# A change to a kernel

A Trainium2 kernel in raw Bass. Each change is traced through the code before it is run; then its result is given, and at the end why.

## The inputs

From the reference program:

~~~python
D_MODEL = 1024
BATCH = 1
SEQ = 256
DEPTH = 2
CHUNK = 64
N_A_LAYERS = DEPTH // 2
N_B_LAYERS = DEPTH - N_A_LAYERS
HEAD_DIM = 64
SB_HEADS = D_MODEL // HEAD_DIM
SB_BLOCK = 128
SW_Q_HEADS = D_MODEL // HEAD_DIM
SW_KV_HEADS = max(1, SW_Q_HEADS // 8)
SW_WINDOW = 128
SW_WINDOW_CHUNKS = SW_WINDOW // CHUNK
ROPE_THETA = 10000.0
N_GROUPS = 4
EXPERTS_PER_GROUP = 8
TOP_K_IN_GROUP = 2
EXPERT_FF = D_MODEL // 2
RMS_EPS = 1e-6
NEG_INF = -1e30
kernel_name = "yoco_stickbreak_swa_sink_hmoe"
_drawn_inputs = setup_inputs
def setup_inputs(seed: int = 0) -> dict:
    key = jax.random.key(seed)
    ks = jax.random.split(key, 20)
    f32 = jnp.float32
    D, NA, NB, L = D_MODEL, N_A_LAYERS, N_B_LAYERS, DEPTH
    G, Eg, F = N_GROUPS, EXPERTS_PER_GROUP, EXPERT_FF
    def nrm(k, shape, scale):
        return jax.random.normal(k, shape, f32) * scale
    def gain(k, shape):
        return 1.0 + 0.02 * jax.random.normal(k, shape, f32)
    sb_w = SB_HEADS * HEAD_DIM
    q_w = SW_Q_HEADS * HEAD_DIM
    kv_w = 2 * SW_KV_HEADS * HEAD_DIM
    return {
        "x": jax.random.normal(ks[0], (BATCH, SEQ, D), f32),
        "a_norm": gain(ks[1], (NA, D)),
        "a_w_qkv": nrm(ks[2], (NA, D, 3 * sb_w), D ** -0.5),
        "a_w_o": nrm(ks[3], (NA, sb_w, D), sb_w ** -0.5),
        "kv_norm": gain(ks[4], (D,)),
        "kv_w": nrm(ks[5], (D, kv_w), D ** -0.5),
        "b_norm": gain(ks[6], (NB, D)),
        "b_w_q": nrm(ks[7], (NB, D, q_w), D ** -0.5),
        "b_sinks": nrm(ks[8], (NB, SW_Q_HEADS), 0.5),
        "b_w_o": nrm(ks[9], (NB, q_w, D), q_w ** -0.5),
        "ffn_norm": gain(ks[10], (L, D)),
        "moe_w_group": nrm(ks[11], (L, D, G), D ** -0.5),
        "moe_b_group": nrm(ks[12], (L, G), 0.01),
        "moe_w_router": nrm(ks[13], (L, D, G, Eg), D ** -0.5),
        "moe_b_router": nrm(ks[14], (L, G, Eg), 0.01),
        "moe_w_gate": nrm(ks[15], (L, G, Eg, D, F), D ** -0.5),
        "moe_w_up": nrm(ks[16], (L, G, Eg, D, F), D ** -0.5),
        "moe_w_down": nrm(ks[17], (L, G, Eg, F, D), F ** -0.5),
        "final_norm": gain(ks[18], (D,)),
    }
def setup_inputs(seed=0):
    import zlib
    import numpy as np
    out = dict(_drawn_inputs(seed))
    spreads = {}
    factors = {'kv_norm': 3.284,
     'b_norm': 7.267,
     'b_sinks': 8.0,
     'moe_b_router': 3.561,
     'final_norm': 2.909}
    for name, (base, spread) in spreads.items():
        noise = np.random.default_rng([zlib.crc32(name.encode()), seed]).standard_normal(out[name].shape)
        drawn = base * np.exp(spread * noise) if base else spread * noise
        out[name] = __import__('jax').numpy.asarray(drawn.astype(out[name].dtype))
    for name, factor in factors.items():
        out[name] = (out[name] * factor).astype(out[name].dtype)
    return out
~~~

## The kernel

This version passes the check below. Parts that the changes do not touch are left out, as marked.

~~~python
from contextlib import ExitStack
import numpy as np
import concourse.bass as bass
from concourse import mybir
F32 = mybir.dt.float32
BF16 = mybir.dt.bfloat16
I32 = mybir.dt.int32
U32 = mybir.dt.uint32
ALU = mybir.AluOpType
ACT = mybir.ActivationFunctionType
AX = mybir.AxisListType
P = 128
SEQ, D = 256, 1024
T = SEQ // P
KD = D // P
DH = 64
HEADS = D // DH
PAIRS = HEADS // 2
KVH = 2
CHUNK = 64
NCH = SEQ // CHUNK
NG, NE = 4, 8
EXP = NG * NE
NPAD = 8
NLOG = NPAD + EXP
FF = D // 2
CAP = 32
QUAD = P // CAP
RING = 12
SLOT = 4096
# ... lines 31 to 40 stand in the diff
N_GAIN = 5
A_ID = 0
A_GAIN = A_ID + P
A_REST = A_GAIN + N_GAIN * KD
# ... lines 45 to 51 stand in the diff
A_ROPE = A_TRI + N_TRI
C_COS, C_SIN, C_SINK = 0, T * DH, 2 * T * DH
N_ROPE = C_SINK + PAIRS
N_SMALL = A_ROPE + N_ROPE
# ... lines 56 to 59 left out
def bc(ap, axis, n):
    shape = list(ap.shape)
    assert shape[axis] == 1
    shape[axis] = n
    return ap.broadcast_to(shape)
def in_slots(w, cols):
    w = np.asarray(w)[..., cols]
    k = w.shape[-2] // P
    return np.moveaxis(w.reshape(w.shape[:-2] + (k, P, w.shape[-1])), -3, -2)
def attention_slots(qkv, o):
    slots = [in_slots(qkv, slice(2 * D + 512 * i, 2 * D + 512 * (i + 1))) for i in range(2)]
    for i in range(4):
        cols = np.r_[256 * i:256 * (i + 1), D + 256 * i:D + 256 * (i + 1)]
        slots.append(in_slots(qkv, cols))
    slots += [in_slots(o, slice(512 * i, 512 * (i + 1))) for i in range(2)]
    return np.stack([a.reshape(P, SLOT) for a in slots])
def window_slots(kv, q, o):
    first = np.zeros((P, SLOT), np.float32)
    first[:, 0:KD * 256] = in_slots(kv, slice(0, 256)).reshape(P, -1)
    slots = [first]
    for w in (q, o):
        slots += [in_slots(w, slice(512 * i, 512 * (i + 1))).reshape(P, SLOT) for i in range(2)]
    return np.stack(slots)
def expert_slots(gate, up, down):
    both = np.stack([in_slots(gate, slice(None)), in_slots(up, slice(None))], 3)
    both = both.reshape(NG, NE, P, 2, 2, KD // 2, FF).transpose(0, 1, 4, 2, 3, 5, 6)
    last = in_slots(down, slice(None)).reshape(NG, NE, 1, P, SLOT)
    both = both.reshape(NG, NE, 2, P, SLOT)
    return np.concatenate([both, last], 2).reshape(3 * EXP, P, SLOT)
def small_parameters(a_norm, ffn_norm, kv_norm, b_norm, w_group, w_router, b_group, b_router, sinks):
    a = np.zeros((P, N_SMALL), np.float32)
    shape_constants(a)
    for i, g in enumerate((a_norm[0], ffn_norm[0], kv_norm, b_norm[0], ffn_norm[1])):
        a[:, A_GAIN + KD * i:A_GAIN + KD * (i + 1)] = np.asarray(g).reshape(KD, P).T
    for l in range(2):
        r = np.zeros((P, KD, NLOG), np.float32)
        r[:, :, 0:NG] = in_slots(w_group[l], slice(None))
        r[:, :, NPAD:] = in_slots(np.asarray(w_router[l]).reshape(D, EXP), slice(None))
        a[:, A_ROUTER + KD * NLOG * l:A_ROUTER + KD * NLOG * (l + 1)] = r.reshape(P, KD * NLOG)
        b = a[:, A_BIAS + NLOG * l:A_BIAS + NLOG * (l + 1)]
        b[:, NG:NPAD] = -3.0e38
        b[:, 0:NG] = b_group[l]
        b[:, NPAD:] = np.asarray(b_router[l]).reshape(EXP)
    for i in range(2):
        a[DH * i:DH * (i + 1), A_ROPE + C_SINK:N_SMALL] = np.asarray(sinks[0])[i::2]
    return a
def shape_constants(a):
    row, col = np.arange(P)[:, None], np.arange(P)[None, :]
# ... lines 108 to 113 stand in the diff
        ang = (np.arange(P) + P * t).astype(np.float32)[:, None] * inv[None, :].astype(np.float32)
        cos, sin = np.cos(ang), np.sin(ang)
        a[:, A_ROPE + C_COS + DH * t:A_ROPE + C_COS + DH * (t + 1)] = np.concatenate([cos, cos], 1)
        a[:, A_ROPE + C_SIN + DH * t:A_ROPE + C_SIN + DH * (t + 1)] = np.concatenate([-sin, sin], 1)
    a[:, A_IOTA:A_IOTA + CAP] = np.arange(CAP)
    a[:, A_THR:A_THR + N_THR] = CAP * (1 + np.arange(N_THR))
def build(nc, x, x_t, small_in, w_a, w_moe0, w_b, w_moe1, final_norm, out):
    w_moe = (w_moe0, w_moe1)
    ctx = ExitStack()
    with ctx:
        def sb(name, shape, dt=F32):
            return ctx.enter_context(nc.sbuf_tensor(name, shape, dt))
        def sem(name):
            return ctx.enter_context(nc.semaphore(name))
        ring = sb("ring", [P, RING, SLOT])
        h = sb("h", [P, T, D])
        xT = sb("xT", [P, KD, SEQ])
        oT = sb("oT", [P, KD, SEQ])
        par = sb("par", [P, N_FIXED])
        sil = sb("sil", [P, 2, P])
        hT = sb("hT", [P, 2, P])
        counting = sb("counting", [P, 2, P], BF16)
# ... lines 136 to 142 stand in the diff
        expo = sb("expo", [P, 1])
        one = sb("one", [P, 1])
# ... lines 145 to 151 stand in the diff
        xg = xT[:, 0:KD // 2, :].rearrange("p k n -> p (k n)").rearrange("p (k n) -> p k n", k=KD)
        def cutter(flat, size):
            at = [0]
            def cut(n):
# ... lines 156 to 161 left out
        qT = cut(2 * SEQ).rearrange("p (b q) -> p b q", b=2)
        kT = cut(2 * SEQ).rearrange("p (b k) -> p b k", b=2)
# ... lines 164 to 175 left out
        kdup = cut(KVH * SEQ).rearrange("p (h k) -> p h k", h=KVH)
# ... lines 177 to 186 left out
        pT = xT[:, :, :].rearrange("p k n -> p (k n)").rearrange(
            "p (b m n) -> p b m n", b=2, m=PAIRS)
        flat_o = oT[:, :, :].rearrange("p k n -> p (k n)")
        cut = cutter(flat_o, KD * SEQ)
# ... lines 191 to 210 stand in the diff
        acc = ps[:, 0:4, :].rearrange("p c (t n) -> p t c n", t=T)
# ... lines 212 to 217 stand in the diff
        diag_done = sem("diag_done")
        rstd_row = sem("rstd_row")
        normed = sem("normed")
        landed = [sem(f"landed{i}") for i in range(RING)]
# ... lines 222 to 231 left out
        var_done = sem("var_done")
        rstd_done = sem("rstd_done")
# ... lines 234 to 237 left out
        vchain = sem("vchain")
# ... lines 239 to 265 left out
        max_done = sem("max_done")
        p_exp = sem("p_exp")
        p_done = sem("p_done")
        pt_psum = sem("pt_psum")
# ... lines 270 to 275 stand in the diff
        member_done = sem("member_done")
        rank_psum = sem("rank_psum")
        routed = sem("routed")
        selg_done = sem("selg_done")
        sel_done = sem("sel_done")
# ... lines 281 to 284 left out
        xg_done = sem("xg_done")
# ... lines 286 to 293 left out
        summed = sem("summed")
# ... lines 295 to 304 left out
        def wait_a(eng, i):
            eng.wait_ge(landed[A_AT[i]], 16)
        def wait_b(eng, i, its):
            b = B_AT[i]
            eng.wait_ge(landed[b], its * (16 * PER[0][b]) + 16 * (IN_A[b] + 1))
        def wait_m(eng, layer, s, its, lit):
            b = MOE_AT[layer][s]
            here = 16 * (IN_A[b] + layer * IN_B[b] + MOE_AT[layer][0:s].count(b) + 1)
            if layer == 0:
                eng.wait_ge(landed[b], lit * (16 * PER[0][b]) + here)
            else:
                eng.wait_ge(landed[b], its * (16 * PER[0][b]) + lit * (16 * PER[1][b]) + here)
        def quarters(rows, t, half):
            return rows[:, t, D // 2 * half:D // 2 * (half + 1)].rearrange("p (c n) -> p c n", c=2)
        def xt_bank(n, t):
            return 2 * t + (4 if n == 2 else 0)
        def rows_stand(eng, n, t):
            if n == 0:
                eng.wait_ge(x_in[t], 16)
            elif n % 2:
                eng.wait_ge(h_done, 4 * (n // 2) + 2 * (t + 1))
            else:
# ... lines 327 to 333 stand in the diff
                    quad(g, eng.snap(lit + before), lit)
# ... lines 335 to 340 stand in the diff
                eng.reg_mov(bound, n)
            return n
        @block.sync
        def _(sp_):
# ... lines 345 to 351 left out
            sp_.dma_start(par[:, 0:A_REST], small_in[:, 0:A_REST]).then_inc(const_in, 16)
            flat_xt = xT[:, :, :].rearrange("p k n -> p (k n)")
            for i, (k0, k1) in enumerate(FIRST_BLOCKS):
                r = slice(SEQ * k0, SEQ * k1)
                sp_.dma_start(flat_xt[:, r], x_t[:, r]).then_inc(xt_in[i], 16)
                r = slice(512 * k0, 512 * k1)
# ... lines 358 to 362 left out
            sp_.dma_start(par[:, A_REST:N_FIXED], small_in[:, A_REST:N_FIXED]).then_inc(params_in, 16)
            for i in range(2, N_A):
                load(A_AT[i], w_a[i])
            def load_layer(layer, before):
                def load_quad(g, its, lit):
                    for s in range(SLOTS_QUAD):
                        src = w_moe[layer][bass.ds(g * SLOTS_QUAD + s, 1)].rearrange("a p n -> (a p) n")
                        load(MOE_AT[layer][s], src, its, layer * RING + s + 1)
                return passes(sp_, layer, before, load_quad)
            n1 = load_layer(0, 0)
            its = sp_.snap(n1 * NQ)
# ... lines 374 to 378 left out
            n2 = load_layer(1, its)
            sp_.wait_ge(freed, sp_.snap((n1 + n2) * NQ) * SLOTS_QUAD + RING + 1)
# ... lines 381 to 388 left out
        def _(pool):
# ... lines 390 to 394 left out
            nc.gpsimd.memset(qT[:, :, :], 0.0).then_inc(zeroed, 1)
# ... lines 396 to 408 left out
            def free_experts(layer, before):
                pool.wait_ge(counted, layer + 1)
                nc.gpsimd.tensor_copy(npass[:, layer:layer + 1], cnt[:, 1:2]).then_inc(routed, 1)
# ... lines 412 to 427 left out
            nc.gpsimd.tensor_scalar(counting[:, 1, :], nones, -1.0, None, ALU.mult).then_inc(prepared, 1)
# ... lines 429 to 434 left out
            n1 = free_experts(0, 0)
# ... lines 436 to 441 left out
            for i in range(4):
                t, half = i // 2, i % 2
                pool.wait_ge(rope_dve, i + 1)
                r = q_rows[:, t, 512 * half:512 * (half + 1)]
                nc.gpsimd.tensor_tensor(r, r, ropes[:, half, :], ALU.add).then_inc(rope_done, 1)
# ... lines 447 to 459 left out
        def _(act):
            after_attention = ps[:, 5:7, :].rearrange("p b n -> p (b n)")
            def square(n, t, its=None):
                rows = h[:, t, :]
                unread = (v_rows[:, t, :], after_attention, q_rows[:, t, :], after_attention,
                          flat_x[:, t, :])[n]
                if n == 4:
                    sums_stand(act, its)
                    rows = acc[:, t, :, :]
# ... lines 469 to 486 left out
            nc.scalar.memzero(idx8[:, 0, 0, 0:1]).then_inc(y_act, 1)
# ... lines 488 to 490 left out
            def store_qt(m):
# ... lines 492 to 494 left out
                nc.scalar.activation(qT[:, m % 2, :], ps[:, 0, 0:SEQ], ACT.Copy).then_inc(qt_stored, 1)
# ... lines 496 to 517 left out
            def moe(layer, before):
# ... lines 519 to 526 left out
                def quad(g, it, lit):
                    for k in range(KD):
                        act.wait_ge(xg_psum, it * KD + (k + 1))
                        nc.scalar.activation(xg[:, k, :], ps[:, B_XG[k % 2], 0:QUAD * CAP], ACT.Copy,
                                             scale=gain[:, gi, k:k + 1]).then_inc(xg_done, 1)
                    for e in range(QUAD):
                        b = e % 2
                        if e % 2:
                            act.wait_ge(selt_psum, it * (QUAD // 2) + (e // 2 + 1))
                            nc.scalar.activation(selT.rearrange("p x t n -> p (x t n)"), ps[:, B_SEL, :],
                                                 ACT.Copy).then_inc(selt_done, 1)
                        act.wait_ge(gu_psum, it * QUAD + (e + 1))
                        nc.scalar.activation(sil[:, b, :], ps[:, B_GU, 0:P], ACT.Silu
                                             ).then_inc(silu_done, 1)
                        act.wait_ge(ht_psum, it * QUAD + (e + 1))
                        nc.scalar.activation(hT[:, b, :], ps[:, B_HT, 0:P], ACT.Copy).then_inc(ht_done, 1)
                        act.wait_ge(y_psum, it * QUAD + (e + 1))
                        nc.scalar.activation(yq, ps[:, B_Y, 0:D // 4], ACT.Copy).then_inc(y_act, 1)
                return passes(act, layer, before, quad)
            n1 = moe(0, 0)
# ... lines 547 to 555 left out
            def store_q(i):
                act.wait_ge(qt_psum, i + 1)
                t, m0 = i // 2, 4 * (i % 2)
                nc.scalar.activation(qbd[0:DH, m0:m0 + 4, :, 0, :],
                                     ps[0:DH, i, :].rearrange("p (m c q) -> p m c q", m=4, c=2),
# ... lines 561 to 589 left out
            store_q(2)
            store_q(3)
            exp_scores(2)
            exp_scores(3)
# ... lines 594 to 599 stand in the diff
        def _(dve):
            chain = [0]
            def link(ins):
                chain[0] += 1
                ins.then_inc(vchain, 1)
                dve.wait_ge(vchain, chain[0])
            def mark(ins):
                chain[0] += 1
                ins.then_inc(vchain, 1)
                return chain[0]
            V = nc.vector
            def store_transposed(n, gains):
                for t in range(T):
                    dve.wait_ge(xt_psum, T * (n - 1) + t + 1)
                    for gi, dst in gains:
                        src = ps[:, xt_bank(n, t) + 1, :].rearrange("p (k q) -> p k q", k=4)
                        d = dst[:, 4:8, P * t:P * (t + 1)]
                        if gi is None:
                            last = V.tensor_copy(d, src)
                        else:
                            last = V.tensor_tensor(d, src, bc(gain[:, gi, 4:8].unsqueeze(2), 2, P), ALU.mult)
                    last.then_inc(xt_dve, 1)
            V.memset(cnt[:, :], 0.0)
            dve.wait_ge(const_in, 16)
            for i, (k0, k1) in enumerate(FIRST_BLOCKS):
                dve.wait_ge(xt_in[i], 16)
                for k in range(k0, k1):
                    last = V.tensor_scalar(xTa[:, k, :], xT[:, k, :], gain[:, 0, k:k + 1], None, ALU.mult)
                last.then_inc(gained, 1)
            for t in range(T):
                dve.wait_ge(rstd_done, t + 1)
                V.tensor_scalar(diag[:, t, :], ident, ss[:, 2, t:t + 1], -1.0, ALU.mult, ALU.mult
                                ).then_inc(diag_done, 1)
            def store_v(i):
                t, half = i % 2, i // 2
                dve.wait_ge(v_psum, i + 1)
                V.tensor_scalar(v_rows[:, t, 512 * half:512 * (half + 1)], ps[:, 4 + i, :],
                                ss[:, 2, t:t + 1], None, ALU.mult).then_inc(v_done, 1)
# ... lines 638 to 648 left out
            for i in range(PAIRS + 3):
                if i < PAIRS:
# ... lines 651 to 653 left out
                    V.tensor_tensor(kT[:, i % 2, ::-1], ps[:, 1, 0:SEQ], bc(one[:, :], 1, SEQ), ALU.mult
                                    ).then_inc(kt_stored, 1)
                if 0 <= i - 1 < PAIRS:
                    m = i - 1
                    dve.wait_ge(leave_done, m + 1)
                    for a in range(2):
                        last = V.tensor_tensor_scan(leave[:, a, :], leave[:, a, :], first_key, 0.0,
                                                    ALU.mult, ALU.add)
                    link(last)
# ... lines 663 to 665 left out
                    for first, n in ((0, P), (P, SEQ)):
                        r = slice(first, first + n)
                        last = V.tensor_tensor(w_rows[:, :, r][:, :, ::-1], leave[:, :, r], take[:, :, r],
                                               ALU.mult)
                    last.then_inc(w_done, 1)
                if 0 <= i - 3 < PAIRS:
                    m = i - 3
                    dve.wait_ge(o_psum, m + 1)
                    V.tensor_copy(oT[:, m, :], ps[:, 6 + m % 2, 0:SEQ]).then_inc(o_done, 1)
            def add_attention(layer, i):
                r = slice(512 * (i % 2), 512 * (i % 2 + 1))
                dve.wait_ge(wo_psum, 4 * layer + i + 1)
                V.tensor_tensor(h[:, i // 2, r], h[:, i // 2, r], ps[:, WO_BANKS[layer][i], :], ALU.add
                                ).then_inc(h_done, 1)
            for i in range(4):
                add_attention(0, i)
# ... lines 682 to 687 stand in the diff
                for t in range(T):
                    last = V.scalar_tensor_tensor(out=logit[:, t, :], in0=lg[:, t, :],
                                                  scalar=ss[:, 2, t:t + 1], in1=rbias[:, layer, :],
                                                  op0=ALU.mult, op1=ALU.add)
                link(last)
                for t in range(T):
                    last = V.max(gtop8[:, t, :], logit[:, t, 0:NPAD])
                link(last)
                V.tensor_tensor(gexp[:, :, :], logit[:, :, 0:NG], spread(gtop8[:, :, 0:1], NG), ALU.subtract
                                ).then_inc(gsub_done, 1)
# ... lines 698 to 781 stand in the diff
                    last.then_inc(selw_done, 1)
                    V.tensor_scalar(rank[:, :, cols], rank[:, :, cols], float(-CAP), None, ALU.add)
                    for e in range(QUAD):
                        b = e % 2
# ... lines 786 to 792 stand in the diff
                sums_stand(dve, its)
                V.tensor_copy(quarters(h, t, 1), acc[:, t, 2:4, :]).then_inc(added[t], 1)
            store_transposed(2, [(2, xTkv), (3, xT)])
            def rope(dst, src, tmp, t, nh):
                hd = DH // 2
                for o, i, c0, c in ((dst, src, C_COS, slice(0, DH)),
                                    (tmp[:, :, 0:hd], src[:, :, hd:DH], C_SIN, slice(0, hd)),
                                    (tmp[:, :, hd:DH], src[:, :, 0:hd], C_SIN, slice(hd, DH))):
                    angles = angles_sinks[:, c0 + DH * t + c.start:c0 + DH * t + c.stop]
                    last = V.scalar_tensor_tensor(out=o, in0=i, scalar=ss[:, 2, t:t + 1],
                                                  in1=bc(angles.unsqueeze(1), 1, nh),
                                                  op0=ALU.mult, op1=ALU.mult)
                return last
            def rope_q(i):
# ... lines 807 to 809 left out
                t, half = i // 2, i % 2
                rope(*(a.rearrange("p (h d) -> p h d", h=8)
                       for a in (q_rows[:, t, 512 * half:512 * (half + 1)], ps[:, 6 + half, :],
                                 ropes[:, half, :])), t, 8).then_inc(rope_dve, 1)
            def store_q(i):
                dve.wait_ge(qt_psum, i + 1)
                t, m0 = i // 2, 4 * (i % 2)
                V.tensor_scalar(qbd[DH:P, m0:m0 + 4, :, 1, :],
                                ps[DH:P, i, :].rearrange("p (m c q) -> p m c q", m=4, c=2),
                                SCALE, None, ALU.mult).then_inc(qt_dve, 1)
# ... lines 820 to 832 left out
            def normalise(c):
# ... lines 834 to 838 left out
                V.tensor_tensor(pB[:, b, :, 0:w], pB[:, b, :, 0:w],
                                bc(sumB[:, b, :].unsqueeze(2), 2, w), ALU.mult).then_inc(p_done, 1)
# ... lines 841 to 888 left out
            for t in range(T):
# ... lines 890 to 892 left out
                for half in range(2):
                    gains = fgain[:, D // 2 * half:D // 2 * (half + 1)].rearrange("p (c n) -> p c n", c=2)
                    V.scalar_tensor_tensor(out=quarters(h, t, half), in0=acc[:, t, 2 * half:2 * half + 2, :],
                                           scalar=ss[:, 2, t:t + 1], in1=gains, op0=ALU.mult, op1=ALU.mult
                                           ).then_inc(out_done, 1)
        @block.tensor
        def _(pe):
            MM = nc.tensor.matmul
            def warm(bank, count):
                for _ in range(count):
                    MM(ps[:, bank, 2 * P:4 * P], ident, par[:, 0:2 * P], start=True, stop=True)
# ... lines 904 to 908 left out
                                                   h[:, t, P * k:P * (k + 1)], ident)
                    last.then_inc(xt_psum, 1)
            def xt_stands(n, t):
                pe.wait_ge(xt_act, T * (n - 1) + t + 1)
# ... lines 913 to 919 stand in the diff
                          start=k == 0, stop=k == KD - 1)
            for i, (k0, k1) in enumerate(FIRST_BLOCKS):
                pe.wait_ge(gained, i + 1)
                if k1 == KD:
# ... lines 924 to 926 left out
                for k in range(k0, k1):
# ... lines 928 to 932 left out
            for t in range(T):
# ... lines 934 to 936 left out
                if t == 0:
                    pe.wait_ge(tri_in, 16)
                    pe.wait_ge(diag_done, T)
                    for u in range(T):
                        last = MM(ps[:, B_ROW, P * u:P * (u + 1)], nones, diag[:, u, :], start=True, stop=True)
                    last.then_inc(rstd_row, 1)
            def project_out(layer, i, its=None, m0=0, m1=KD):
                t, half = i // 2, i % 2
                if m0 == 0 and layer == 0:
                    wait_a(pe, 6 + half)
                elif m0 == 0:
                    wait_b(pe, 3 + half, its)
                w = slot(B_AT[3 + half] if layer else A_AT[6 + half]).rearrange("p (m n) -> p m n", m=KD)
                for m in range(m0, m1):
                    last = MM(ps[:, WO_BANKS[layer][i], :], oT[:, m, P * t:P * (t + 1)], w[:, m, :],
# ... lines 952 to 954 left out
            for i in range(PAIRS + 3):
                if i < PAIRS:
# ... lines 957 to 960 left out
                    for j, stored in enumerate((qt_stored, kt_stored)):
                        if m:
                            pe.wait_ge(stored, m)
                        for k in range(KD):
                            c0 = 256 * j + P * (m % 2)
# ... lines 966 to 974 left out
                if 0 <= i - 1 < PAIRS:
# ... lines 976 to 982 left out
                    for z, r in heads:
                        MM(z[:, 0:P], qT[r, b, 0:P], kT[r, b, P:SEQ], start=True, stop=True,
                           skip_group_check=True)
                    for z, r in heads:
                        last = MM(z[:, P:3 * P], qT[r, b, P:SEQ], kT[r, b, :], start=True, stop=True,
                                  skip_group_check=True)
# ... lines 989 to 1004 left out
                if 0 <= i - 3 < PAIRS:
# ... lines 1006 to 1010 left out
                    for kt in range(2):
                        for a in range(2):
                            hd = 2 * m + a
                            last = MM(ps[DH * a:DH * (a + 1), 6 + b, P * kt:SEQ],
                                      v_rows[:, kt, DH * hd:DH * (hd + 1)],
                                      wA[:, b, a, SEQ * kt:SEQ if kt == 0 else SEQ + P],
                                      start=kt == 0, stop=kt == 1, skip_group_check=True)
# ... lines 1018 to 1025 left out
            pe.wait_ge(o_done, PAIRS)
            for i, m0 in enumerate((6, 6, 6, 0)):
                project_out(0, i, None, m0)
            def moe(layer, before):
                transpose_rows(1 + 2 * layer)
# ... lines 1031 to 1052 stand in the diff
                    for t in range(T):
                        for c in range(4):
                            r = slice(CAP * c, CAP * (c + 1))
                            last = MM(acc[:, t, c, :], selT[r, e % 2, t, :], yq[r, :], start=False,
# ... lines 1057 to 1063 stand in the diff
                                pe.wait_ge(xg_done, it * KD + (k - 1))
                            for t in range(T):
                                last = MM(ps[:, B_XG[k % 2], 0:QUAD * CAP], h[:, t, P * k:P * (k + 1)],
                                          selg[:, t, :], start=t == 0, stop=t == T - 1)
                            last.then_inc(xg_psum, 1)
                    def gate_up(e, half):
                        s = 3 * e + half
# ... lines 1071 to 1078 stand in the diff
                                          w[:, :, k, P * j:P * (j + 1)],
                                          start=kk == 0, stop=kk == KD - 1, skip_group_check=True)
                        last.then_inc(gu_psum if half else gu_half, 1)
                    def keep_warm(e, i):
# ... lines 1083 to 1089 stand in the diff
                        pe.wait_ge(selw_done, it + 1)
                        for x in range(2):
                            for t in range(T):
                                at = P * (T * x + t)
                                for c in range(4):
                                    last = MM(ps[CAP * c:CAP * (c + 1), B_SEL, at:at + P],
# ... lines 1096 to 1102 stand in the diff
                            transpose_shares(e - 1)
                        if e:
                            keep_warm(e, 0)
                            gate_up(e, 0)
                            keep_warm(e, 1)
                        gate_up(e, 1)
                        if e:
                            combine(it, e - 1)
                        pe.wait_ge(hact_done, it * QUAD + (e + 1))
                        nc.tensor.transpose(ps[:, B_HT, 0:P], sil[:, b, :], ident).then_inc(ht_psum, 1)
                        pe.wait_ge(ht_done, it * QUAD + (e + 1))
                        pe.wait_ge(y_act, it * QUAD + (e + 1))
                        keep_warm(e, 2)
                        wait_m(pe, layer, 3 * e + 2, before, lit)
                        w = slot(MOE_AT[layer][3 * e + 2]).rearrange("p (j n) -> p j n", j=4)
                        for j in range(4):
                            for c in range(4):
                                last = MM(ps[CAP * c:CAP * (c + 1), B_Y, 0:256],
                                          hT[:, b, CAP * j:CAP * (j + 1)],
                                          w[:, j, 256 * c:256 * (c + 1)],
                                          start=j == 0, stop=j == 3, skip_group_check=True)
                        last.then_inc(y_psum, 1)
                    combine(it, QUAD - 1)
                return passes(pe, layer, before, quad)
            n1 = moe(0, 0)
            its = pe.snap(n1 * NQ)
            transpose_rows(2)
            def project_q(i, k0=0, k1=KD):
                t, half = i // 2, i % 2
                if k0 == 0:
                    wait_b(pe, 1 + half, its)
                if k0 == 0 and i >= 2:
# ... lines 1135 to 1151 left out
            def scores(c):
# ... lines 1153 to 1158 left out
                k0 = max(0, CHUNK * (c - 1))
# ... lines 1160 to 1200 left out
            for hk in range(KVH):
                for t in range(T):
                    c0 = SEQ * hk + P * t
# ... lines 1204 to 1261 left out
~~~

## The check

Each version is built for the chip and then run in the instruction-level simulator with its race detector on. The run must end, and the outputs must be finite and agree with the reference within bounds. A version can fail by a data race, a semaphore race, a deadlock, NaN or inf, wrong values, a read of memory that it has not written, or a refusal by the build. The simulator fills memory that was never written with NaN and refuses most reads of bytes that still belong to an earlier tile. The race detector takes semaphore waits and drains, with what follows from them, as order. Queue order serves between TensorE's matmuls and transposes, except in the row-tile case below; on another engine it does not order a compute instruction's write after an earlier compute instruction's read, whatever the distance. It also counts as data races, when nothing orders them, two engines on one PSUM bank and 32-partition quadrant, reads included; two matmuls from different row tiles of one tiling mode into one bank and quadrant; and two Pool instructions in which different Q7 cores both read or both write the same 16 partitions, the cores being counted from each operand's start partition. A wait on an engine's compute instruction covers its earlier compute instructions. Most reads of SBUF or PSUM bytes last written under another tensor's name are refused, padding included.

## Change 1, to the kernel above

~~~diff
--- before.py
+++ after.py
@@ -31,10 +31,11 @@
 NQ = EXP // QUAD
 SLOTS_QUAD = 3 * QUAD
 N_A, N_B = 8, 5
-WARM_START = 4
+WARM_START = 16
 FIRST_BLOCKS = ((0, 2), (2, 4), (4, 8))
 WARM_LAST = (3, 3, 3)
 EPS = 1e-6
+OTHER_GROUP = -1.0e30
 FAR = 10000.0
 SCALE = DH ** -0.5
 N_THR = SEQ // CAP - 1
@@ -45,7 +46,8 @@
 A_IOTA = A_REST
 A_THR = A_IOTA + CAP
 A_ROUTER = A_THR + 8
-A_BIAS = A_ROUTER + 2 * KD * NLOG
+A_FOLD = A_ROUTER + 2 * KD * NLOG
+A_BIAS = A_FOLD + NLOG
 N_FIXED = A_BIAS + 2 * NLOG
 A_TRI = N_FIXED
 N_TRI = 5 * P
@@ -108,6 +110,8 @@
     a[:, A_ID:A_ID + P] = row == col
     first = [(P - row == i).astype(np.float32) for i in (col, col, P + col)]
     a[:, A_TRI:A_TRI + N_TRI] = np.concatenate(first + [row < col, np.full((P, P), -1.0)], 1)
+    for i in range(2):
+        a[DH * i:DH * i + NLOG, A_FOLD:A_BIAS] = np.eye(NLOG)
     half = DH // 2
     inv = np.float32(10000.0) ** (-np.arange(half, dtype=np.float32) / np.float32(half))
     for t in range(T):
@@ -136,7 +140,7 @@
         member = sb("member", [P, T, EXP], BF16)
         idx8 = sb("idx8", [P, 2, T, 8], U32)
         tokw = sb("tokw", [P, T, EXP])
-        rank = sb("rank", [P, T, EXP])
+        rank = sb("rank", [P, T, EXP + QUAD])
         ss = sb("ss", [P, 3, T])
         npass = sb("npass", [P, 2], I32)
         cnt = sb("cnt", [P, 2])
@@ -145,7 +149,8 @@
         ps = ctx.enter_context(nc.psum_tensor("ps", [P, 8, 512], F32))
         ident = par[:, A_ID:A_ID + P]
         gain = par[:, A_GAIN:A_GAIN + N_GAIN * KD].rearrange("p (i k) -> p i k", i=N_GAIN)
-        wr = par[:, A_ROUTER:A_BIAS].rearrange("p (l k n) -> p l k n", l=2, k=KD)
+        fold = par[:, A_FOLD:A_BIAS]
+        wr = par[:, A_ROUTER:A_FOLD].rearrange("p (l k n) -> p l k n", l=2, k=KD)
         rbias = par[:, A_BIAS:N_FIXED].rearrange("p (l n) -> p l n", l=2)
         iota = par[:, A_IOTA:A_IOTA + CAP]
         xTkv = oT
@@ -191,20 +196,18 @@
         selg = cut(T * QUAD * CAP).rearrange("p (t n) -> p t n", t=T)
         selT = cut(2 * T * P).rearrange("p (x t n) -> p x t n", x=2, t=T)
         yq = cut(D // 4)
+        lgT = flat_o[:, T * QUAD * CAP:T * QUAD * CAP + T * P].rearrange("p (t n) -> p t n", t=T)
         tiny = cutter(flat_o[:, D:2 * D], D)
         logit = tiny(T * NLOG).rearrange("p (t n) -> p t n", t=T)
         gtop8 = tiny(T * 8).rearrange("p (t n) -> p t n", t=T)
         etop8 = tiny(T * 8).rearrange("p (t n) -> p t n", t=T)
-        esel = tiny(T * 8).rearrange("p (t n) -> p t n", t=T)
-        goh = tiny(T * NG).rearrange("p (t n) -> p t n", t=T)
+        gne = tiny(T * NG).rearrange("p (t n) -> p t n", t=T)
         gexp = tiny(T * NG).rearrange("p (t n) -> p t n", t=T)
         gsum = tiny(T)
-        oh = tiny(2 * T * NE).rearrange("p (r t n) -> p r t n", r=2, t=T)
-        prod = tiny(T * EXP).rearrange("p (t g e) -> p t g e", t=T, g=NG)
+        oh = tiny(2 * T * EXP).rearrange("p (r t n) -> p r t n", r=2, t=T)
+        among = tiny(T * EXP).rearrange("p (t n) -> p t n", t=T)
         e2 = tiny(T)
         w12 = tiny(2 * T).rearrange("p (r t) -> p r t", r=2)
-        wsum = tiny(T * NE).rearrange("p (t n) -> p t n", t=T)
-        msum = tiny(T * NE).rearrange("p (t n) -> p t n", t=T)
         thr = tiny(8)
         fgain = ring[:, MOE_AT[1][0], 0:D]
         flat_x = xT[:, :, :].rearrange("p k n -> p (k n)").rearrange("p (t n) -> p t n", t=T)
@@ -212,6 +215,7 @@
         B_ROW = 3
         B_GU, B_Y, B_HT, B_SEL = 4, 5, 6, 7
         B_XG = (B_SEL, B_Y)
+        B_LOGIT = (4, 7)
         first_in = [sem(f"first_in{i}") for i in range(len(FIRST_BLOCKS) - 1)]
         xt_in = [sem(f"xt_in{i}") for i in range(len(FIRST_BLOCKS))]
         gained = sem("gained")
@@ -270,6 +274,8 @@
         pt_done = sem("pt_done")
         ob_psum = sem("ob_psum")
         ob_done = sem("ob_done")
+        half_psum = sem("half_psum")
+        half_done = sem("half_done")
         lg_psum = sem("lg_psum")
         gsub_done = sem("gsub_done")
         gexp_done = sem("gexp_done")
@@ -327,7 +333,7 @@
                 eng.wait_ge(added[t], 2)
         def sums_stand(eng, its):
             eng.wait_ge(summed, its * QUAD)
-        def passes(eng, layer, before, quad):
+        def passes(eng, layer, before, quad, begin=None):
             def quads(r):
                 with nc.Fori(0, NQ, engines=[eng.engine], hint_back_edge=True) as g:
                     lit = eng.snap(r * NQ + g)
@@ -335,6 +341,8 @@
             bound = eng.alloc_register(f"bound{layer}")
             eng.reg_mov(bound, 1)
             with nc.Fori(0, bound, engines=[eng.engine]) as r:
+                if begin:
+                    begin()
                 quads(r)
                 eng.wait_ge(routed, layer + 1)
                 n = eng.value_load(npass[0:1, layer:layer + 1], min_val=1, max_val=SEQ // CAP)
@@ -594,6 +602,7 @@
             store_pT(2)
             store_pT(3)
             n2 = moe(1, its)
+            act.wait_ge(selg_done, act.snap((n1 + n2) * NQ) + 2)
             for t in range(T):
                 square(4, t, act.snap((n1 + n2) * NQ))
         @block.vector
@@ -682,6 +691,9 @@
             def spread(x3, n):
                 return bc(x3, 2, n)
             def route(layer):
+                for t in range(T):
+                    dve.wait_ge(half_psum, T * layer + t + 1)
+                    V.tensor_copy(lgT[:, t, :], ps[:, B_LOGIT[t], 0:P]).then_inc(half_done, 1)
                 dve.wait_ge(lg_psum, layer + 1)
                 lg = ps[:, 4, 0:T * 64].rearrange("p (t n) -> p t n", t=T)[:, :, 0:NLOG]
                 dve.wait_ge(rstd_done, T * (2 + 2 * layer))
@@ -698,84 +710,81 @@
                 for t in range(T):
                     last = V.max_index(idx8[:, 0, t, :], gtop8[:, t, :], logit[:, t, 0:NPAD])
                 link(last)
-                link(V.tensor_tensor(goh[:, :, :], bc(iota[:, 0:NG].unsqueeze(1), 1, T),
-                                     spread(idx8[:, 0, :, 0:1], NG), ALU.is_equal))
-                link(V.tensor_tensor(prod[:, :, :, :],
-                                     logit[:, :, NPAD:].rearrange("p t (g e) -> p t g e", g=NG),
-                                     bc(goh[:, :, :].unsqueeze(3), 3, NE), ALU.mult))
-                link(V.tensor_reduce(esel[:, :, :], prod.rearrange("p t g e -> p t e g"), AX.X, ALU.add))
-                for t in range(T):
-                    last = V.max(etop8[:, t, :], esel[:, t, :])
+                link(V.tensor_tensor(gne[:, :, :], bc(iota[:, 0:NG].unsqueeze(1), 1, T),
+                                     spread(idx8[:, 0, :, 0:1], NG), ALU.not_equal))
+                for t in range(T):
+                    last = V.scalar_tensor_tensor(out=among[:, t, :].rearrange("p (g e) -> p g e", g=NG),
+                                                  in0=bc(gne[:, t, :].unsqueeze(2), 2, NE),
+                                                  scalar=OTHER_GROUP,
+                                                  in1=logit[:, t, NPAD:].rearrange("p (g e) -> p g e", g=NG),
+                                                  op0=ALU.mult, op1=ALU.add)
+                link(last)
+                for t in range(T):
+                    last = V.max(etop8[:, t, :], among[:, t, :])
                 link(last)
                 V.tensor_tensor(e2.unsqueeze(2), etop8[:, :, 1:2], etop8[:, :, 0:1], ALU.subtract
                                 ).then_inc(gsub_done, 1)
                 for t in range(T):
-                    last = V.max_index(idx8[:, 1, t, :], etop8[:, t, :], esel[:, t, :])
-                found = mark(last)
+                    last = V.max_index(idx8[:, 1, t, :], etop8[:, t, :], among[:, t, :])
+                link(last)
+                for r in range(2):
+                    last = V.tensor_tensor(oh[:, r, :, :], bc(iota.unsqueeze(1), 1, T),
+                                           spread(idx8[:, 1, :, r:r + 1], EXP), ALU.is_equal)
+                link(last)
+                V.tensor_tensor(member[:, :, :], oh[:, 0, :, :], oh[:, 1, :, :], ALU.add
+                                ).then_inc(member_done, 1)
                 dve.wait_ge(gexp_done, 2 * layer + 1)
                 summed = mark(V.tensor_reduce(gsum, gexp[:, :, :], AX.X, ALU.add))
-                dve.wait_ge(vchain, found)
-                for r in range(2):
-                    last = V.tensor_tensor(oh[:, r, :, :], bc(iota[:, 0:NE].unsqueeze(1), 1, T),
-                                           spread(idx8[:, 1, :, r:r + 1], NE), ALU.is_equal)
-                chosen = mark(last)
+                dve.wait_ge(member_done, layer + 1)
+                base = mark(V.tensor_scalar(rank[:, :, 0:EXP], member[:, :, :], -FAR, FAR, ALU.mult, ALU.add))
+                dve.wait_ge(vchain, summed)
                 dve.wait_ge(gexp_done, 2 * layer + 2)
-                dve.wait_ge(vchain, summed)
                 product = mark(V.scalar_tensor_tensor(out=w12[:, 0, :], in0=e2, scalar=1.0, in1=gsum,
                                                       op0=ALU.add, op1=ALU.mult))
-                dve.wait_ge(vchain, chosen)
-                both_experts = mark(V.tensor_tensor(msum[:, :, :], oh[:, 0, :, :], oh[:, 1, :, :], ALU.add))
-                dve.wait_ge(vchain, product)
-                first_share = mark(V.reciprocal(w12[:, 0, :], w12[:, 0, :]))
-                def per_group(dst, x3):
-                    return V.tensor_tensor(dst.rearrange("p t (g e) -> p t g e", g=NG),
-                                           bc(goh[:, :, :].unsqueeze(3), 3, NE),
-                                           bc(x3.unsqueeze(2), 2, NG), ALU.mult)
-                dve.wait_ge(vchain, both_experts)
-                per_group(member[:, :, :], msum[:, :, :]).then_inc(member_done, 1)
-                dve.wait_ge(vchain, first_share)
+                dve.wait_ge(rank_psum, layer + 1)
+                dve.wait_ge(vchain, base)
+                link(V.tensor_tensor(rank[:, :, 0:EXP], rank[:, :, 0:EXP],
+                                     ps[:, 5, 0:T * EXP].rearrange("p (t n) -> p t n", t=T), ALU.add))
+            def share(layer):
+                link(V.reciprocal(w12[:, 0, :], w12[:, 0, :]))
                 shares = mark(V.tensor_tensor(w12[:, 1, :], w12[:, 0, :], e2, ALU.mult))
-                dve.wait_ge(member_done, layer + 1)
-                base = mark(V.tensor_scalar(rank[:, :, :], member[:, :, :], -FAR, FAR, ALU.mult, ALU.add))
+                fullest = mark(V.reduce_max(cnt[:, 0:1], ps[:, B_HT, 0:EXP], AX.X))
                 dve.wait_ge(vchain, shares)
                 for r in range(2):
                     last = V.tensor_tensor(oh[:, r, :, :], oh[:, r, :, :],
-                                           spread(w12[:, r, :].unsqueeze(2), NE), ALU.mult)
+                                           spread(w12[:, r, :].unsqueeze(2), EXP), ALU.mult)
                 weighted = mark(last)
-                dve.wait_ge(rank_psum, layer + 1)
-                dve.wait_ge(vchain, base)
-                mark(V.tensor_tensor(rank[:, :, :], rank[:, :, :],
-                                     ps[:, 5, 0:T * EXP].rearrange("p (t n) -> p t n", t=T), ALU.add))
-                dve.wait_ge(vchain, weighted)
-                weights = mark(V.tensor_tensor(wsum[:, :, :], oh[:, 0, :, :], oh[:, 1, :, :], ALU.add))
-                fullest = mark(V.reduce_max(cnt[:, 0:1], ps[:, 5, T * EXP:(T + 1) * EXP], AX.X))
-                dve.wait_ge(vchain, weights)
-                placed = mark(per_group(tokw[:, :, :], wsum[:, :, :]))
                 dve.wait_ge(vchain, fullest)
                 V.tensor_scalar(thr[:, 0:N_THR], par[:, A_THR:A_THR + N_THR], cnt[:, 0:1], 1.0,
                                 ALU.is_lt, ALU.add, accum_out=cnt[:, 1:2]).then_inc(counted, 1)
-                dve.wait_ge(vchain, placed)
+                dve.wait_ge(vchain, weighted)
+                link(V.tensor_tensor(tokw[:, :, :], oh[:, 0, :, :], oh[:, 1, :, :], ALU.add))
             def moe(layer, before):
                 store_transposed(1 + 2 * layer, [(None, xT)])
                 route(layer)
-                def quad(g, it, lit):
-                    cols = bass.ds(g * QUAD, QUAD)
-                    def by_expert(rows):
-                        return rows.rearrange("p (e s) -> p e s", e=QUAD)
-                    def chosen_rows():
-                        for t in range(T):
-                            last = V.tensor_tensor(by_expert(selg[:, t, :]), bc(iota.unsqueeze(1), 1, QUAD),
-                                                   bc(rank[:, t, cols].unsqueeze(2), 2, CAP), ALU.is_equal)
-                        return last
-                    chosen_rows().then_inc(sel_done, 1)
-                    dve.wait_ge(sel_done, it * 2 + 1)
+                def by_expert(rows):
+                    return rows.rearrange("p (e s) -> p e s", e=QUAD)
+                def chosen_rows(cols):
+                    for t in range(T):
+                        last = V.tensor_tensor(by_expert(selg[:, t, :]), bc(iota.unsqueeze(1), 1, QUAD),
+                                               bc(rank[:, t, cols].unsqueeze(2), 2, CAP), ALU.is_equal)
+                    return last
+                def select(cols, chosen):
+                    chosen_rows(cols).then_inc(sel_done, 1)
+                    dve.wait_ge(sel_done, chosen)
                     for t in range(T):
                         last = V.tensor_scalar(selg[:, t, :], selg[:, t, :], ss[:, 2, t:t + 1], None,
                                                ALU.mult)
                     last.then_inc(selg_done, 1)
+                select(slice(0, QUAD), 1 if layer == 0 else dve.snap(before * 2 + 2))
+                share(layer)
+                def begin():
+                    V.tensor_scalar(rank[:, :, EXP:EXP + QUAD], rank[:, :, 0:QUAD], float(-CAP), None, ALU.add)
+                def quad(g, it, lit):
+                    cols = bass.ds(g * QUAD, QUAD)
                     dve.wait_ge(xg_psum, it * KD + KD)
-                    chosen_rows().then_inc(sel_done, 1)
-                    dve.wait_ge(sel_done, it * 2 + 2)
+                    chosen_rows(cols).then_inc(sel_done, 1)
+                    dve.wait_ge(sel_done, it * 2 + (2 + layer))
                     for t in range(T):
                         last = V.tensor_tensor(by_expert(selg[:, t, :]), by_expert(selg[:, t, :]),
                                                bc(tokw[:, t, cols].unsqueeze(2), 2, CAP), ALU.mult)
@@ -786,7 +795,8 @@
                         dve.wait_ge(silu_done, it * QUAD + (e + 1))
                         V.tensor_tensor(sil[:, b, :], sil[:, b, :], ps[:, B_GU, P:2 * P], ALU.mult
                                         ).then_inc(hact_done, 1)
-                return passes(dve, layer, before, quad)
+                    select(bass.ds(g * QUAD + QUAD, QUAD), it * 2 + (3 + layer))
+                return passes(dve, layer, before, quad, begin)
             n1 = moe(0, 0)
             its = dve.snap(n1 * NQ)
             for t in range(T):
@@ -913,7 +923,7 @@
                 pe.wait_ge(xt_dve, T * (n - 1) + t + 1)
             pe.wait_ge(zeroed, 1)
             for _ in range(WARM_START):
-                MM(ps[:, 7, 0:SEQ], qT[:, 0, 0:P], qT[:, 0, :], start=True, stop=True)
+                MM(ps[:, 7, 0:SEQ // 4], qT[:, 0, 0:P], qT[:, 0, 0:SEQ // 4], start=True, stop=True)
             def project_v(half, k, t):
                 wv = slot(A_AT[half]).rearrange("p (k n) -> p k n", k=KD)
                 return MM(ps[:, 4 + 2 * half + t, :], xTa[:, k, P * t:P * (t + 1)], wv[:, k, :],
@@ -1031,22 +1041,32 @@
                 pe.wait_ge(prepared, 1)
                 for t in range(T):
                     xt_stands(1 + 2 * layer, t)
-                    for k in range(KD):
-                        last = MM(ps[:, 4, 64 * t:64 * t + NLOG], xT[:, k, P * t:P * (t + 1)],
-                                  wr[:, layer, k, :], start=k == 0, stop=k == KD - 1)
-                last.then_inc(lg_psum, 1)
-                def start_sums(t):
-                    for c in range(4):
+                    for i in range(KD // 2):
+                        for u in range(2):
+                            k0 = A_ROUTER + (KD * layer + 2 * i + u) * NLOG
+                            last = MM(ps[DH * u:DH * (u + 1), B_LOGIT[t], 0:P], par[:, k0:k0 + DH],
+                                      xT[:, 2 * i + u, P * t:P * (t + 1)], start=i == 0,
+                                      stop=i == KD // 2 - 1, skip_group_check=True)
+                    last.then_inc(half_psum, 1)
+                def start_sums(t, c0, c1):
+                    for c in range(c0, c1):
                         MM(acc[:, t, c, :], ident, h[:, t, D // 4 * c:D // 4 * (c + 1)], start=t == 0,
                            stop=False, skip_group_check=True)
-                start_sums(0)
+                pe.wait_ge(half_done, T * (layer + 1))
+                for t in range(T):
+                    last = MM(ps[:, 4, 64 * t:64 * t + NLOG], lgT[:, t, :], fold, start=True, stop=True,
+                              skip_group_check=True)
+                last.then_inc(lg_psum, 1)
+                start_sums(0, 0, 4)
+                start_sums(1, 0, 2)
                 pe.wait_ge(member_done, layer + 1)
                 for t in range(T + 1):
                     for u in range(min(t + 1, T)):
-                        last = MM(ps[:, 5, EXP * t:EXP * (t + 1)], counting[:, 0 if u == t else 1, :],
+                        dst = ps[:, 5, EXP * t:EXP * (t + 1)] if t < T else ps[:, B_HT, 0:EXP]
+                        last = MM(dst, counting[:, 0 if u == t else 1, :],
                                   member[:, u, :], start=u == 0, stop=u == min(t, T - 1))
                 last.then_inc(rank_psum, 1)
-                start_sums(1)
+                start_sums(1, 2, 4)
                 def combine(it, e):
                     pe.wait_ge(selt_done, it * (QUAD // 2) + (e // 2 + 1))
                     pe.wait_ge(y_act, it * QUAD + (e + 2))
@@ -1057,7 +1077,7 @@
                                       stop=False, skip_group_check=True)
                     last.then_inc(summed, 1)
                 def quad(g, it, lit):
-                    pe.wait_ge(selg_done, it + 1)
+                    pe.wait_ge(selg_done, it + (1 + layer))
                     def gather(ks):
                         for k in ks:
                             if k >= 2:
@@ -1071,8 +1091,10 @@
                         wait_m(pe, layer, s, before, lit)
                         w = slot(MOE_AT[layer][s]).rearrange("p (u k f) -> p u k f", u=2, k=4)
                         for k in range(4):
+                            kk = 4 * half + k
+                            if e == 0:
+                                pe.wait_ge(xg_done, it * KD + (kk + 1))
                             for j in range(4):
-                                kk = 4 * half + k
                                 last = MM(ps[CAP * j:CAP * (j + 1), B_GU, 0:2 * P].rearrange(
                                               "p (u f) -> p u f", u=2),
                                           xg[:, kk, CAP * e:CAP * (e + 1)],
@@ -1083,7 +1105,6 @@
                         if e == QUAD - 1:
                             warm(B_HT, WARM_LAST[i])
                     gather(range(KD // 2))
-                    pe.wait_ge(xg_done, it * KD + KD // 2)
                     gate_up(0, 0)
                     gather(range(KD // 2, KD))
                     def transpose_shares(e0):
@@ -1096,7 +1117,6 @@
                                               selg[:, t, CAP * (e0 + x):CAP * (e0 + x + 1)], ident,
                                               start=True, stop=True, skip_group_check=True)
                         last.then_inc(selt_psum, 1)
-                    pe.wait_ge(xg_done, it * KD + KD)
                     for e in range(QUAD):
                         b = e % 2
                         if e % 2:
~~~

### Trace

1. The hunks, in order.
 - WARM_START goes 4→16 with narrower matmuls on bank 7. OTHER_GROUP is added.
 - A_FOLD adds 40 columns to `par`, two stacked `eye(40)`.
 - `rank` widens to EXP+QUAD=36.
 - `lgT` is flat_o[256:512]. The tiny buffers become `gne`, a 32-wide `oh`, and `among`.
 - B_LOGIT=(4,7); new semaphores are `half_psum` and `half_done`.
 - `passes` gets `begin`. ACT waits for `selg_done` before square(4).
 - `route` is rewritten and `share` split off. `select` runs one quad ahead.
 - PE computes router logits transposed in two halves, then folds them. Counts go to bank 6, and `start_sums` is split.
 - `xg_done` waits move inside `gate_up` for e=0.

2. Space. Offsets: A_REST=168, A_IOTA=168, A_THR=200, A_ROUTER=208, A_FOLD=848, A_BIAS=888, N_FIXED=968, so `par` takes 3872 B. Sum in bytes: ring 196608, h+xT+oT 24576, par 3872, sil+hT 2048, counting 512, member 128, idx8 128, tokw 256, rank 288, then ss, npass, cnt, expo and one 48 (160 if each is padded to 32). That gives 228464, or 228576 padded, against 229376. Growth is 192 B, and the total stays within the 224 KiB range, so it likely fits. Tiny: 80+16+16+8+8+2+128+64+2+4+8=336 of 1024.

3. Logit halves. The stationary is `par[:, k0:k0+DH]`, 64 columns for a 40-column weight. For layer 1, k=7, k0=208+15·40=808 and the read ends at 872, inside fold (848..888), which the same DMA loads. Output rows 40..63 and 104..127 are finite junk. Is it folded in? `fold` has rows 0..39 and 64..103 as identity and zeros elsewhere, so it vanishes. Out[token, n] = lgT[n]+lgT[64+n] = even k plus odd k, which is the full sum. Outputs at partitions 0 and 64 lie in different quadrants, so each `start=i == 0` clears only its own bits; both use all 128 rows, so there are no differing row tiles.

4. Banks 4 and 7. ACT's square for n=1 and n=3 writes banks 5 and 6 (`ps[:, 5:7, :]`); 4 and 7 avoid it. Earlier readers of 7 feed h, whose transposes await `h_done`. DVE reads bank 4 after half_psum T·layer+1 while PE writes bank 7. PE rewrites bank 4 only after `half_done` 2 (4 in layer 1). Counts agree: two increments per layer on each semaphore.

5. `lgT` bytes. They are oT bytes, last read by PE in project_out. DVE waited for all four `wo_psum` in add_attention, so the overwrite is ordered. ACT later writes `selT` over them after `selt_psum`, increments that follow the fold matmuls on PE. The tensor name is the same throughout.

6. `start_sums(1, 0, 2)` moved earlier. Bank c columns 256..511 get start=False after the t=0 matmuls cleared the bank's bits, so it overwrites. Transposed rows in banks 0..3 were read before both `xt_stands`. Nothing is disturbed.

7. Routing. `gne` is 0 for the chosen group: 0·(−1e30)+logit is exact. Others round to −1e30. Exactly eight experts are real, so `V.max` returns only those, and ties at −1e30 never enter. Indices are 0..31 and iota holds 0..31, so `oh` is right at width EXP. `member` is the sum, 0 or 1, exact in bf16. Links stand between gne, among, etop8, idx8, oh and member. e2 is rewritten by ACT while max_index reads etop8, which is different memory.

8. `share`. Is `product` finished before the reciprocal? The rank addition's `link` waits for the whole chain, product included. w12[1] waits through the reciprocal's own `link`; the oh products wait for `shares`; tokw waits for `weighted` and is linked. All vchain use is outside Fori, so the Python counts hold.

9. Bank 6 read by DVE after `select` has already released PE. PE gathers write banks 7 and 5 and gate_up bank 4. PE's first write to bank 6 is the transpose after `hact_done` it·4+1, a DVE instruction behind share; keep_warm reaches B_HT only at e=3. Bank 5's rank read is linked before `select`. Both reads are ordered. ACT's square over banks 5 and 6 precedes rstd_done, which precedes member_done and hence the counts.

10. Counts for selection, N0 quads in layer 0. Before the loop sel_done=1, selg_done=1. Quad 0: chosen_rows gives 2 (waits 0·2+2), select gives 3 (waits 3), selg_done=2. Quad 1 waits 4 and 5. PE waits selg_done it+1: 1, 2, as needed. The end is 2·N0+1 and N0+1. Layer 1: preselect waits 2·N0+2, the quad at it=N0 waits 2·N0+3, then 2·N0+4; PE waits N0+2. The last value is N+2, exactly what ACT awaits before square(4). All agree.

11. Rank values. Pass 0 `begin`: rank[32:36]=rank[0:4]−32. Quad 0 lowers rank[0:4]. At g=7 `bass.ds(32, 4)` ends at 36, in bounds, and holds the next pass's ranks; pass 1 quad 0 then reads rank[0:4], equal to it. `begin` carries no increment: is its write ordered before the g=7 read, and its read before the decrement? The `sel_done` wait in quad 0 follows it on DVE and covers earlier DVE instructions. The decrement is covered by select's own wait before the next `begin`. For g=0..6, select reads columns the decrement did not touch.

12. Early overwrite of `selg`. At quad end DVE has waited silu_done it·4+4, behind gu_psum for e=3, which follows transpose_shares(2), the last reader. The re-selection waits `xg_psum` it·8+8, which PE posts after selg_done, so write-after-write is ordered too. In the next quad PE's bank 7 and 5 writes follow combine's waits on `selt_done` it·2+2 and `y_act` it·4+5.

13. Surplus select at a layer's end reads ss and writes selg. In layer 0, square(2) and the xTkv stores over flat_o need added[t]≥2; `added` includes a DVE copy queued after the select. In layer 1 square(4) has no such wait, and the new selg_done wait supplies it.

14. Removed xg_done waits. For e=0, kk=0..3 waits it·8+1..4 and kk=4..7 waits 5..8. Later e, the bank 7 transposes and bank 5 y all follow xg_done 8. ACT needs only xg_psum, and gather(4..7) needs xg_done 3..6, already reachable. No cycle appears.

15. Warm-up: qT is zeroed (`zeroed`), columns 0..63 suffice, and bank 7 belongs to PE there.

16. Weighing. No fault was found. The riskiest access is the look-ahead `select` writing `selg` and reading rstd at a layer's end; it is closed by silu_done, `added`, and `act.wait_ge(selg_done, ... + 2)`. Residual risk is the left-out lines and the builder's acceptance of `ALU.not_equal`. The forecast is a pass.

Verdict before the run: it passes the check (chance of passing: 88 in 100).

### Result

The version passed the check. It also gave the right result on a Trainium2 chip.

## Why change 1 passed

A near version failed with a data race:

~~~text
RaceCondition: Single-core race (core 0)
WRITE(ss) without proper synchronization with prior op READ(ss) which is DVE instruction #431, but this WRITE is only synchronized with DVE instructions through #428.
Prior Instruction I-1723 : DVE TensorScalarPtr wait:S[sel_done]>=R[DVE_tmp_1720] out=[dt.float32@oT_set:[[2048, 128], [1, 128]]] in=[dt.float32@oT_set:[[2048, 128], [1, 128]], dt.float32@ss_set+4:[[6, 128], [1, 1]]] op0=AluOpType.mult reverse0=False op1=AluOpType.bypass reverse1=False apply_transpose=False is_tensor_scalar_addr=False is_scalar_tensor_tensor=False is_tensor_tensor_scan=False negate_second_output=False 
[cut]
~~~

From that version to this one:

~~~diff
--- before.py
+++ after.py
@@ -32,5 +32,5 @@
 SLOTS_QUAD = 3 * QUAD
 N_A, N_B = 8, 5
-WARM_START = 4
+WARM_START = 16
 FIRST_BLOCKS = ((0, 2), (2, 4), (4, 8))
 WARM_LAST = (3, 3, 3)
@@ -603,4 +603,5 @@
             store_pT(3)
             n2 = moe(1, its)
+            act.wait_ge(selg_done, act.snap((n1 + n2) * NQ) + 2)
             for t in range(T):
                 square(4, t, act.snap((n1 + n2) * NQ))
@@ -923,5 +924,5 @@
             pe.wait_ge(zeroed, 1)
             for _ in range(WARM_START):
-                MM(ps[:, 7, 0:SEQ], qT[:, 0, 0:P], qT[:, 0, :], start=True, stop=True)
+                MM(ps[:, 7, 0:SEQ // 4], qT[:, 0, 0:P], qT[:, 0, 0:SEQ // 4], start=True, stop=True)
             def project_v(half, k, t):
                 wv = slot(A_AT[half]).rearrange("p (k n) -> p k n", k=KD)
~~~

The place most easily broken is the end of layer 1. Each trip of `quad` now ends with `select(bass.ds(g * QUAD + QUAD, QUAD), ...)`, so the last trip selects for a quad that never comes. That surplus call still reads `ss[:, 2, t:t + 1]` and writes `selg`. PE never waits for it, so the `summed` count that lets `square(4, ...)` go says nothing about it.

The near version lacks `act.wait_ge(selg_done, act.snap((n1 + n2) * NQ) + 2)`, and its message shows the gap. The prior read is a DVE multiply that waits on `sel_done`, takes `ss_set+4` (that is `ss[:, 2, 0:1]`) and has its input and output in `oT`, as `select` does. The write of `ss` was ordered only through DVE #428, and the read is #431. The writer is not named; likely it is GpSimd's write of `ss[:, 2, t]` in `norm(4)`, which waits for ACT's final `square` step.

The added count is exact. Each layer gives one `selg_done` before its loop and one per trip, so the total is `(n1 + n2) * NQ + 2`. The wait passes only after the last multiply. Layer 0 has its own order: the next `ss` work needs `added[t]` at 2, and one of those increments is a DVE copy after the surplus select. The rule comes from the stated check: a wait on an engine's compute instruction covers its earlier compute instructions.

The trace in hindsight. The forecast was right. Step 13 decided it: the surplus select reads `ss`, `square(4)` had no wait on it, and the `selg_done` wait supplies one. Step 10 gives the matching total, N+2. Recounting gives the same 228464 B, 336 tiny elements, router read end at column 872, and `sel_done` values 2, 3, 4, 5.

Step 4 partly rested on left-out lines, since `WO_BANKS` is not printed, and step 5 on the left-out body of `cut`, though its start, `at = [0]`, is printed. The pass settles for this build the doubt about `ALU.not_equal` and the space total; the separate chip run gave right results.

To carry over. When work is moved one trip ahead in a loop, trace the surplus call after the last trip: list what it reads as well as writes, and find for each later access that conflicts with it an order that covers that call, such as a wait on it or on a later compute instruction of its engine.
